# A change to a kernel

A Trainium2 kernel in Tile for eight cores. Each change is traced through the code before it is run; then its result is given, and at the end why.

## The reference

~~~python
import math
import jax, jax.numpy as jnp
from jax import lax
import numpy as np
D_MODEL = 2048
BATCH = 1
SEQ = 256
DEPTH = 2
N_MIXERS = 2
N_S5 = (DEPTH + 1) // 2
N_CONV = DEPTH // 2
S5_GROUP = 16
S5_GROUPS = D_MODEL // S5_GROUP
S5_STATE = 64
S5_CHUNK = 128
DT_MIN = 1e-3
DT_MAX = 1e-1
CONV_WIDTH = 31
D_FF = ((8 * D_MODEL + 3 * 256 - 1) // (3 * 256)) * 256
ALPHA = (2 * DEPTH) ** 0.25
BETA = (8 * DEPTH) ** -0.25
LN_EPS = 1e-5
N_MOD = 6
kernel_name = 'hybrid_s5_conformer_conv_deepnorm_adaln'
def layer_norm(x, g, b):
    xf = x.astype(jnp.float32)
    mu = jnp.mean(xf, axis=-1, keepdims=True)
    xc = xf - mu
    var = jnp.mean(xc * xc, axis=-1, keepdims=True)
    return (xc * lax.rsqrt(var + LN_EPS) * g.astype(jnp.float32) + b.astype(jnp.float32)).astype(x.dtype)
def _ssm_combine(e1, e2):
    a1, b1 = e1
    a2, b2 = e2
    return a1 * a2, a2 * b1 + b2
def s5_mixer(u, lam_re, lam_im, log_dt, b_re, b_im, c_re, c_im, d_skip, w_glu):
    f32 = jnp.float32
    bsz, seq, d = u.shape
    lam = lax.complex(lam_re.astype(f32), lam_im.astype(f32))
    dt = jnp.exp(log_dt.astype(f32))[:, None]
    a_bar = jnp.exp(lam * dt)
    b_mat = lax.complex(b_re.astype(f32), b_im.astype(f32))
    b_bar = ((a_bar - 1.0) / lam)[..., None] * b_mat
    c_mat = lax.complex(c_re.astype(f32), c_im.astype(f32))
    steps = jnp.arange(1, S5_CHUNK + 1, dtype=f32)[:, None, None]
    a_pow = jnp.exp(lam * dt * steps)
    a_elems = jnp.broadcast_to(a_bar, (bsz, S5_CHUNK, S5_GROUPS, S5_STATE))
    n_chunks = seq // S5_CHUNK
    u_chunks = u.astype(f32).reshape(bsz, n_chunks, S5_CHUNK, S5_GROUPS, S5_GROUP)
    u_chunks = jnp.transpose(u_chunks, (1, 0, 2, 3, 4))
    def chunk_step(h0, u_c):
        bu = jnp.einsum('btgi,gpi->btgp', u_c.astype(jnp.complex64), b_bar)
        _, h_local = lax.associative_scan(_ssm_combine, (a_elems, bu), axis=1)
        h = h_local + a_pow[None] * h0[:, None]
        y_c = jnp.real(jnp.einsum('btgp,gip->btgi', h, c_mat))
        return h[:, -1], y_c
    h_init = jnp.zeros((bsz, S5_GROUPS, S5_STATE), jnp.complex64)
    _, y = lax.scan(chunk_step, h_init, u_chunks)
    y = jnp.transpose(y, (1, 0, 2, 3, 4)).reshape(bsz, seq, d)
    y = jax.nn.gelu(y + d_skip.astype(f32) * u.astype(f32)).astype(u.dtype)
    vg = y @ w_glu
    return vg[..., :d] * jax.nn.sigmoid(vg[..., d:])
def conv_mixer(u, w_pw1, w_dw, b_dw, g_norm, b_norm, w_pw2):
    d = u.shape[-1]
    ab = u @ w_pw1
    v = ab[..., :d] * jax.nn.sigmoid(ab[..., d:])
    v = lax.conv_general_dilated(
        v, w_dw[:, None, :], window_strides=(1,),
        padding=((CONV_WIDTH - 1, 0),),
        dimension_numbers=('NWC', 'WIO', 'NWC'),
        feature_group_count=d) + b_dw
    v = layer_norm(v, g_norm, b_norm)
    return jax.nn.silu(v) @ w_pw2
def swiglu_ffn(u, w_gu, w_down):
    gu = u @ w_gu
    g, v = jnp.split(gu, 2, axis=-1)
    return (jax.nn.silu(g) * v) @ w_down
def setup_float32(seed: int = 0) -> dict:
    key = jax.random.key(0)
    ks = jax.random.split(key, 24)
    f32 = jnp.float32
    D, G, P, I, F, W = D_MODEL, S5_GROUPS, S5_STATE, S5_GROUP, D_FF, CONV_WIDTH
    nrm = lambda k, shape, s: jax.random.normal(k, shape, f32) * s
    n_idx = jnp.arange(P, dtype=f32)
    return {
        'x': nrm(ks[0], (BATCH, SEQ, D), 1.0),
        'c': nrm(ks[1], (BATCH, D), 1.0),
        'ada_w': nrm(ks[2], (DEPTH, D, N_MOD * D), 0.1 * D ** -0.5),
        'ada_b': nrm(ks[3], (DEPTH, N_MOD * D), 0.01),
        'ln_g': 1.0 + nrm(ks[4], (DEPTH, 2, D), 0.01),
        'ln_b': nrm(ks[5], (DEPTH, 2, D), 0.01),
        's5_lam_re': -0.5 + nrm(ks[6], (N_S5, G, P), 0.01),
        's5_lam_im': math.pi * n_idx + nrm(ks[7], (N_S5, G, P), 0.01),
        's5_log_dt': jax.random.uniform(ks[8], (N_S5, G), f32, math.log(DT_MIN), math.log(DT_MAX)),
        's5_b_re': nrm(ks[9], (N_S5, G, P, I), (2 * I) ** -0.5),
        's5_b_im': nrm(ks[10], (N_S5, G, P, I), (2 * I) ** -0.5),
        's5_c_re': nrm(ks[11], (N_S5, G, I, P), (2 * P) ** -0.5),
        's5_c_im': nrm(ks[12], (N_S5, G, I, P), (2 * P) ** -0.5),
        's5_d': nrm(ks[13], (N_S5, D), 1.0),
        's5_w_glu': nrm(ks[14], (N_S5, D, 2 * D), BETA * D ** -0.5),
        'cv_w_pw1': nrm(ks[15], (N_CONV, D, 2 * D), D ** -0.5),
        'cv_w_dw': nrm(ks[16], (N_CONV, W, D), W ** -0.5),
        'cv_b_dw': nrm(ks[17], (N_CONV, D), 0.01),
        'cv_norm_g': 1.0 + nrm(ks[18], (N_CONV, D), 0.01),
        'cv_norm_b': nrm(ks[19], (N_CONV, D), 0.01),
        'cv_w_pw2': nrm(ks[20], (N_CONV, D, D), BETA * D ** -0.5),
        'ffn_w_gu': nrm(ks[21], (DEPTH, D, 2 * F), D ** -0.5),
        'ffn_w_down': nrm(ks[22], (DEPTH, F, D), BETA * F ** -0.5),
    }
def reference_float32(x, c, ada_w, ada_b, ln_g, ln_b, s5_lam_re, s5_lam_im, s5_log_dt, s5_b_re, s5_b_im,
              s5_c_re, s5_c_im, s5_d, s5_w_glu, cv_w_pw1, cv_w_dw, cv_b_dw, cv_norm_g, cv_norm_b,
              cv_w_pw2, ffn_w_gu, ffn_w_down):
    c_act = jax.nn.silu(c)
    for i in range(DEPTH):
        mod = c_act @ ada_w[i] + ada_b[i]
        sh_m, sc_m, gt_m, sh_f, sc_f, gt_f = [m[:, None, :] for m in jnp.split(mod, N_MOD, axis=-1)]
        j = i // N_MIXERS
        h = x * (1.0 + sc_m) + sh_m
        if i % N_MIXERS == 0:
            y = s5_mixer(h, s5_lam_re[j], s5_lam_im[j], s5_log_dt[j], s5_b_re[j], s5_b_im[j],
                         s5_c_re[j], s5_c_im[j], s5_d[j], s5_w_glu[j])
        else:
            y = conv_mixer(h, cv_w_pw1[j], cv_w_dw[j], cv_b_dw[j], cv_norm_g[j], cv_norm_b[j], cv_w_pw2[j])
        x = layer_norm(ALPHA * x + (1.0 + gt_m) * y, ln_g[i, 0], ln_b[i, 0])
        h = x * (1.0 + sc_f) + sh_f
        y = swiglu_ffn(h, ffn_w_gu[i], ffn_w_down[i])
        x = layer_norm(ALPHA * x + (1.0 + gt_f) * y, ln_g[i, 1], ln_b[i, 1])
    return x
_drawn_inputs = setup_float32
def setup_float32(seed=0):
    import zlib
    import numpy as np
    out = dict(_drawn_inputs(seed))
    spreads = {}
    factors = {'ada_b': 6.92,
     'ln_g': 2.769,
     'ln_b': 2.701,
     's5_lam_re': 64.0,
     's5_lam_im': 64.0,
     's5_log_dt': 64.0,
     's5_b_re': 64.0,
     's5_b_im': 64.0,
     's5_c_re': 64.0,
     's5_c_im': 64.0,
     'cv_b_dw': 8.0,
     'cv_norm_g': 64.0,
     'cv_norm_b': 64.0}
    for name, (base, spread) in spreads.items():
        noise = np.random.default_rng([zlib.crc32(name.encode()), seed]).standard_normal(out[name].shape)
        drawn = base * np.exp(spread * noise) if base else spread * noise
        out[name] = __import__('jax').numpy.asarray(drawn.astype(out[name].dtype))
    for name, factor in factors.items():
        out[name] = (out[name] * factor).astype(out[name].dtype)
    return out
def setup_inputs():
    return {k: jnp.asarray(v).astype(jnp.bfloat16) for k, v in setup_float32(0).items()}
def reference(**inputs):
    out = reference_float32(**{k: v.astype(jnp.float32) for k, v in inputs.items()})
    return jax.tree.map(lambda v: v.astype(jnp.bfloat16), out)
~~~

## The kernel

This version passes the check below. Parts that the changes do not touch are left out, as marked.

~~~python
import math
from concourse import bass, mybir
BF = mybir.dt.bfloat16
F32 = mybir.dt.float32
I32 = mybir.dt.int32
I16 = mybir.dt.int16
ALU = mybir.AluOpType
ACTF = mybir.ActivationFunctionType
AX = mybir.AxisListType
GROUPS = [list(range(8))]
CORES = ("core_a", "core_b", "hbm")
D = 2048
SEQ = 256
FF = 5632
FL = FF // 8
W = 31
ALPHA = 4 ** 0.25
EPS = 1e-5
T8 = 8
NC_ = 32
def input_shard_spec():
    return {
# ... lines 23 to 38 left out
def kernel(tc, ins, outs):
    from contextlib import ExitStack
    with ExitStack() as es:
        es.enter_context(tc.manual_schedule(engines={mybir.EngineType.PE, mybir.EngineType.Pool, mybir.EngineType.DVE, mybir.EngineType.Activation}))
        _kernel(tc, ins, outs, es)
def _kernel(tc, ins, outs, es):
    nc = tc.nc
    V, S, G, PE, SP = nc.vector, nc.scalar, nc.gpsimd, nc.tensor, nc.sync
# ... lines 47 to 51 left out
    def ct(shape, dt, name):
        return cpool.tile(shape, dt, name=name, tag=name)
    def st(shape, dt, tag, bufs=2):
        return spool.tile(shape, dt, name=tag, tag=tag, bufs=bufs)
    def mmps(shape=(128, 512), dt=F32):
        return psum.tile(list(shape), dt, name="mm", tag="mm", bufs=6)
    def auxps(shape=(128, 512), dt=F32):
        return psum.tile(list(shape), dt, name="aux", tag="aux", bufs=2)
# ... lines 60 to 70 left out
    NK = 41
# ... lines 72 to 81 left out
    ZC = st([128, 2, 2, 8, 8, 2, 16], BF, "big16", 1)
# ... lines 83 to 85 left out
    V.memset(Zp[:, 0], 0.0)
    vpad = ct([128, 2, W - 1 + SEQ], BF, "vpad")
    hist = []
    AHEAD = 700 * 1024
    gate = [None]
    def wload(out, in_):
# ... lines 92 to 94 left out
        if gate[0] is not None:
            tc.add_manual_dep(d.ins, gate[0].ins.name, sync_dep, reason="exchange first")
            gate[0] = None
        for prev, n in reversed(hist):
            if ahead >= AHEAD:
                tc.add_manual_dep(d.ins, prev.ins.name, sync_dep, reason="dma queue depth")
                break
            ahead += n
        hist.append((d, size))
        return d
    dtrow = ct([8, 2], BF, "dtrow")
# ... lines 106 to 115 left out
    OFF = {}
# ... lines 117 to 120 left out
    def load_vrow():
        own = bass.ds(pid * 256, 256)
        SP.dma_start(out=vrow[0:24, :], in_=ins["ada_b"].rearrange("l (m n) -> (l m) n", m=6)[:, own].rearrange("a (j n) -> a j n", n=128))
        G.dma_start(out=vrow[24:26, :], in_=ins["s5_d"].rearrange("l (j n) -> (l j) n", n=128))
        for nm in ("ln_g", "ln_b"):
            SP.dma_start(out=vrow[OFF[nm] : OFF[nm] + 8, :], in_=ins[nm].rearrange("l t n -> (l t) n")[:, own].rearrange("a (j n) -> a j n", n=128))
        G.dma_start(out=vrow[OFF["cv_b_dw"] : OFF["cv_b_dw"] + 2, :], in_=ins["cv_b_dw"].rearrange("l (j n) -> (l j) n", n=128))
        G.dma_start(out=vrow[OFF["cv_w_dw"] : OFF["cv_w_dw"] + 62, :], in_=ins["cv_w_dw"].rearrange("l t (j n) -> (l t j) n", n=128))
    def slot():
        return wpool.tile([128, 3072], BF, name="w", tag="w", bufs=12)
    def mslot():
        return wpool.tile([128, 2048], BF, name="m", tag="m", bufs=MSLOTS)
    MSLOTS = 9
    def load_mat(src):
        ts = []
        src = src.rearrange("(k p) n -> p k n", p=128)
        for q in range(2):
            t = mslot()[:].rearrange("p (k n) -> p k n", k=8)
            for e in range(2):
                wload(t[:, 4 * e : 4 * e + 4], src[:, 8 * q + 4 * e : 8 * q + 4 * e + 4, :])
            ts.append(t)
        return lambda k, c: ts[k // 8][:, k % 8, 128 * c : 128 * c + 128]
    def load_ada(l, m):
        return load_mat(ins["ada_w"][l, :, bass.ds(pid * 256 + m * 2048, 256)])
    def load_cols(w, off):
        return load_mat(w[:, bass.ds(pid * 256 + off, 256)])
    def load_gu(l):
        ts = [slot()[:, 0:2816].rearrange("p (k n) -> p k n", k=2) for _ in range(8)]
        for parts in (((0, 0, 384), (1, 0, 448)), ((0, 384, 704), (1, 448, 704))):
            for q, t in enumerate(ts):
                for gv, a, b in parts:
                    src = ins["ffn_w_gu"][l, 256 * q : 256 * q + 256, bass.ds(pid * FL + gv * FF + a, b - a)]
                    wload(t[:, :, gv * FL + a : gv * FL + b], src.rearrange("(k p) n -> p k n", p=128))
        return ts
    def load_down(l):
        ts = []
        for q in range(4):
            t = slot()
            w = ins["ffn_w_down"][l, :, 512 * q : 512 * q + 512]
            for a, b in ((0, 3), (3, 5)):
                wload(t[:, 512 * a : 512 * b].rearrange("p (k n) -> p k n", k=b - a), w[64 + 128 * a : 64 + 128 * b].rearrange("(k p) n -> p k n", p=128))
            G.memset(t[0:64, 2560:3072], 0.0)
            wload(t[64:128, 2560:3072], w[0:64, :])
            ts.append(t)
        return ts
    SP.dma_start(out=braw[:, 0], in_=ins["s5_b_re"][0].rearrange("(a e) p i -> (e p) a i", e=2))
# ... lines 167 to 190 left out
    V.tensor_tensor(out=lrt[:], in0=lam[:], in1=dt[:].unsqueeze(1).broadcast_to([128, 2, 8]), op=ALU.mult)
    bK = [128, NK, 8]
    tA, tB_, tC = (slot()[:].bitcast(F32) for _ in range(3))
    v3 = lambda t, i: t[:, 328 * i : 328 * i + 328].rearrange("p (k a) -> p k a", a=8)
    angr, Emag, ang, nr = (v3(tA, i) for i in range(4))
    sn, cs = v3(tB_, 0), v3(tB_, 1)
    MAGIC = 12582912.0
    CW1 = 6.28125
    CW2 = 2 * math.pi - CW1
    PI_ = 3.1415925
# ... lines 201 to 204 left out
        V.tensor_tensor(out=ang[:, k], in0=lrt[:, 1, :].unsqueeze(1).broadcast_to(sh_), in1=kb, op=ALU.mult)
        yield
        V.tensor_scalar(out=nr[:, k], in0=ang[:, k], scalar1=1.0 / (2 * math.pi), scalar2=MAGIC, op0=ALU.mult, op1=ALU.add)
        yield
        V.tensor_scalar(out=nr[:, k], in0=nr[:, k], scalar1=MAGIC, scalar2=None, op0=ALU.subtract)
        yield
        V.scalar_tensor_tensor(out=ang[:, k], in0=nr[:, k], scalar=-CW1, in1=ang[:, k], op0=ALU.mult, op1=ALU.add)
        yield
        V.scalar_tensor_tensor(out=ang[:, k], in0=nr[:, k], scalar=-CW2, in1=ang[:, k], op0=ALU.mult, op1=ALU.add)
        yield
        V.tensor_scalar(out=ang[:, k], in0=ang[:, k], scalar1=PI_, scalar2=-PI_, op0=ALU.min, op1=ALU.max)
    def tables_b(a, b):
        k = slice(a, b)
        S.activation(cs[:, k], ang[:, k], ACTF.Sin, scale=0.5)
        S.activation(sn[:, k], ang[:, k], ACTF.Sin)
        S.activation(cs[:, k], cs[:, k], ACTF.Square)
        V.tensor_scalar(out=cs[:, k], in0=cs[:, k], scalar1=-2.0, scalar2=1.0, op0=ALU.mult, op1=ALU.add)
    V.tensor_tensor(out=angr, in0=lrt[:, 0, :].unsqueeze(1).broadcast_to(bK), in1=kvi[:].unsqueeze(2).broadcast_to(bK), op=ALU.mult)
# ... lines 223 to 226 left out
    V.tensor_tensor(out=den[:], in0=lam[:], in1=lam[:], op=ALU.mult)
    next(ta)
    rden = ct([128, 8], F32, "rden")
    V.tensor_tensor(out=rden[:], in0=den[:, 0], in1=den[:, 1], op=ALU.add)
# ... lines 231 to 234 left out
    V.tensor_tensor(out=rl[:], in0=lam[:], in1=rden[:].unsqueeze(1).broadcast_to([128, 2, 8]), op=ALU.mult)
    next(ta)
    ch = ct([128, 16], F32, "ch")
    V.tensor_scalar(out=ch[:], in0=psc[:, 0:16], scalar1=0.5, scalar2=None, op0=ALU.mult)
    next(ta, None)
    cact = ct([128, 16], BF, "cact")
    V.scalar_tensor_tensor(out=cact[:], in0=cth[:], scalar=1.0, in1=ch[:], op0=ALU.add, op1=ALU.mult)
    tables_b(0, 9)
    pw = ct([128, 2, 9, 8], F32, "pw")
    V.tensor_tensor(out=pw[:, 1], in0=Emag[:, 0:9, :], in1=sn[:, 0:9, :], op=ALU.mult)
    V.tensor_tensor(out=pw[:, 0], in0=Emag[:, 0:9, :], in1=cs[:, 0:9, :], op=ALU.mult)
# ... lines 246 to 257 left out
    V.tensor_tensor(out=tcf[:, 0], in0=ai1, in1=rl[:, 1], op=ALU.mult)
    V.tensor_scalar(out=am1[:], in0=pw[:, 0, 1, :], scalar1=1.0, scalar2=None, op0=ALU.subtract)
    V.tensor_tensor(out=cf[:, 1], in0=ai1, in1=rl[:, 0], op=ALU.mult)
    V.tensor_tensor(out=cf[:, 0], in0=am1[:], in1=rl[:, 0], op=ALU.mult)
    V.tensor_tensor(out=tcf[:, 1], in0=am1[:], in1=rl[:, 1], op=ALU.mult)
    V.tensor_tensor(out=cf[:, 0], in0=cf[:, 0], in1=tcf[:, 0], op=ALU.add)
    V.tensor_tensor(out=cf[:, 1], in0=cf[:, 1], in1=tcf[:, 1], op=ALU.subtract)
# ... lines 265 to 270 left out
    V.tensor_tensor(out=tB[0], in0=braw[:, 0], in1=cr_, op=ALU.mult)
    V.tensor_tensor(out=tB[2], in0=braw[:, 1], in1=cr_, op=ALU.mult)
    V.tensor_tensor(out=tB[1], in0=braw[:, 1], in1=ci_, op=ALU.mult)
    V.tensor_tensor(out=tB[3], in0=braw[:, 0], in1=ci_, op=ALU.mult)
    V.tensor_tensor(out=Bb[:, 0], in0=tB[0], in1=tB[1], op=ALU.subtract)
    V.tensor_tensor(out=Bb[:, 1], in0=tB[2], in1=tB[3], op=ALU.add)
    def cmul(dst, pk, x, E, ri, two, h=None):
        aa = slice(0, 8) if h is None else slice(4 * h, 4 * h + 4)
        sZ = [128, 8, aa.stop - aa.start, 16]
        pbc = lambda q: pwx[:, q, pk : pk + 8, aa]
        xbc = lambda q: x[:, q, aa].unsqueeze(1).broadcast_to(sZ)
        E.tensor_tensor(out=two[:, 0, :, aa], in0=pbc(0), in1=xbc(ri), op=ALU.mult)
        E.tensor_tensor(out=two[:, 1, :, aa], in0=pbc(1), in1=xbc(1 - ri), op=ALU.mult)
        for e in range(2):
            pp = slice(64 * e, 64 * e + 64)
            f = lambda t: t.rearrange("p k a i -> p (k a) i") if h is None else t
            E.tensor_tensor(out=f(dst[pp, ri, :, aa, e]), in0=f(two[pp, 0, :, aa]), in1=f(two[pp, 1, :, aa]), op=ALU.subtract if ri == 0 else ALU.add)
    Cc = ct([128, 2, 8, 16], BF, "Cc")
    ps = auxps((128, 2, 2, 128), BF)
# ... lines 290 to 292 left out
    for ri in range(2):
        for e in range(2):
            pp = slice(64 * e, 64 * e + 64)
            src = ps[pp, ri].rearrange("p h (a e o) -> p (h a) e o", a=4, e=2)[:, :, e, :]
            S.copy(Cc[pp, ri], src)
            S.mul(Cp[pp, ri, :, e], src, 1.0 - 2.0 * ri)
    ps = auxps()
    PE.matmul(ps[:, 0:128], lhsT=vrow[:], rhs=ident[:], start=True, stop=True)
    vec = ct([128, 128], F32, "vec")
    S.copy(vec[:], ps[:, 0:128])
    def vcol(nm, idx=0):
        return vec[:, OFF[nm] + 2 * idx : OFF[nm] + 2 * idx + 2]
    mods = [ct([128, 6, 2], F32, f"mod{l}") for l in range(2)]
    def gemv_mm(w):
        ps = auxps()
        for j in range(2):
            for k in range(16):
                PE.matmul(ps[:, j : j + 1], lhsT=w(k, j), rhs=cact[:, k : k + 1], start=(k == 0), stop=(k == 15))
        return ps
    def gemv_add(l, m, ps):
        V.tensor_tensor(out=mods[l][:, m, :], in0=ps[:, 0:2], in1=vec[:, 12 * l + 2 * m : 12 * l + 2 * m + 2], op=ALU.add)
        return mods[l][:, m, :]
    def gemv(l, m, w):
        return gemv_add(l, m, gemv_mm(w))
    def plus1(t, name, scale=1.0):
        r = ct([128, 2], F32, name)
        V.tensor_scalar(out=r[:], in0=t, scalar1=1.0, scalar2=scale, op0=ALU.add, op1=ALU.mult)
        return r
    def gb(l, which, sc1, sh, name):
        g = ct([128, 2], F32, name + "g")
        b = ct([128, 2], F32, name + "b")
        V.tensor_tensor(out=g[:], in0=vcol("ln_g", 2 * l + which), in1=sc1[:], op=ALU.mult)
        V.tensor_tensor(out=b[:], in0=vcol("ln_b", 2 * l + which), in1=sc1[:], op=ALU.mult)
        V.tensor_tensor(out=b[:], in0=b[:], in1=sh, op=ALU.add)
        return g, b
    env = {}
    H = 128
    FM = 266
    class Exchange:
        def __init__(self, tiles):
            self.t = tiles
            self.inc = {}
            self.cm = tc.collective(replica_groups=GROUPS, shared_outs=[t[:] for t in tiles], sems=len(tiles))
            self.cc = self.cm.__enter__()
        def trigger(self, i, in_, pattern="R p f -> S p R f"):
            kw = {"repeat": pattern} if pattern.startswith("R p f") else {"rearrange": pattern}
            self.inc[i] = self.cc.remote_dma_broadcast_einops(self.t[i][:], in_, remote_sem=self.cc.sems[i], **kw)
        def wait(self, i):
            self.cc.wait_inc(self.cc.sems[i], self.inc[i], acquire=[self.t[i][:]])
        def send(self, i, in_):
            self.trigger(i, in_)
            self.wait(i)
        def close(self):
            self.cm.__exit__(None, None, None)
    def square_of(z):
        sq = st([128, 2, H], F32, "sq")
        S.activation(sq[:], z, ACTF.Square)
        return sq
    def stats_mm(z, sq, dst):
        ps = auxps()
        for q, n, t in ((0, 2, z), (2, 1, sq[:])):
            for j in range(2):
                PE.matmul(ps[:, q : q + n], lhsT=t[:, j, :], rhs=invd[:, 0:n], start=(j == 0), stop=(j == 1))
        V.tensor_copy(dst, ps[:, 0:3])
    def token_stats(all_f32):
        mq = st([128, 3], F32, "smq", 4)
        env["arrived"] = V.tensor_reduce(out=mq[:], in_=all_f32.rearrange("p r f -> p f r"), axis=AX.X, op=ALU.add)
        w = st([128, 1], F32, "nw")
        y = st([128, 1], F32, "ny", 4)
        V.scalar_tensor_tensor(out=w[:], in0=mq[:, 0:1], scalar=mq[:, 1:2], in1=mq[:, 2:3], op0=ALU.mult, op1=ALU.add)
        V.tensor_scalar(out=w[:], in0=w[:], scalar1=0.0, scalar2=EPS, op0=ALU.max, op1=ALU.add)
        G.tensor_tensor(out=y[:], in0=w[:], in1=mhalf[:], op=ALU.pow)
        return y[:], mq[:, 1:2]
    def spread_dg(y, neg):
        dg = st([128, 2, H], F32, "dg")
        V.tensor_scalar(out=dg[:, 0, :], in0=identf[:], scalar1=y, scalar2=None, op0=ALU.mult)
        V.tensor_scalar(out=dg[:, 1, :], in0=identf[:], scalar1=y, scalar2=neg, op0=ALU.mult, op1=ALU.mult)
        return dg
    def spread_mm(dg):
        ps = auxps()
        PE.matmul(ps[:, 0:256], lhsT=onesf[:], rhs=dg[:].rearrange("p a t -> p (a t)"), start=True, stop=True)
        ab = st([128, 2, H], F32, "ab", 3)
        S.copy(ab[:], ps[:, 0:256].rearrange("p (a t) -> p a t", a=2))
        return ab
    def spread(y, neg):
        return spread_mm(spread_dg(y, neg))
    def new_msg(gp, bp, hf):
        msg = st([128, FM], I16, "msg")
        if hf == 0:
            m = msg[:, 0:260].bitcast(BF).rearrange("p (j n) -> p j n", j=2)
            V.tensor_copy(m[:, :, 128], gp[:])
            V.tensor_copy(m[:, :, 129], bp[:])
        else:
            V.memset(msg[:, 0:260].rearrange("p (j n) -> p j n", j=2)[:, :, 128:130], 0)
        return msg
    def fill_msg(msg, z, gp):
        for j in range(2):
            V.tensor_scalar(out=msg[:, 130 * j : 130 * j + 128].bitcast(BF), in0=z[:, j, :], scalar1=gp[:, j : j + 1], scalar2=None, op0=ALU.mult)
    def mstat(t):
        return t[..., 260:266].bitcast(F32)
    def zk(zall, hf, k):
        r, j = divmod(k, 2)
        n = 130 if hf == 0 else 128
        return zall[:, r, 130 * j : 130 * j + n].bitcast(BF)
    def ztiles(t="gz"):
        return [st([128, 8, FM], I16, f"{t}{h}", 1) for h in range(2)]
    def ytiles():
        return [st([128, 8, 256], BF, f"gy{h}", 1) for h in range(2)]
    def alpha_gb(l, which, name):
        g = ct([128, 2], F32, name + "ga")
        b = ct([128, 2], F32, name + "ba")
        V.tensor_scalar(out=g[:], in0=vcol("ln_g", 2 * l + which), scalar1=ALPHA, scalar2=None, op0=ALU.mult)
        V.tensor_scalar(out=b[:], in0=vcol("ln_b", 2 * l + which), scalar1=ALPHA, scalar2=None, op0=ALU.mult)
        return g, b
    def ln_own(z, ab, g, b):
        sh_ = [128, 2, H]
        t = st(sh_, F32, "lnt")
        ax = st(sh_, F32, "ax")
        V.tensor_tensor(out=t[:], in0=z[:], in1=ab[:, 0, :].unsqueeze(1).broadcast_to(sh_), op=ALU.mult)
        V.tensor_tensor(out=t[:], in0=t[:], in1=ab[:, 1, :].unsqueeze(1).broadcast_to(sh_), op=ALU.add)
        for j in range(2):
            S.activation(ax[:, j, :], t[:, j, :], ACTF.Identity, scale=g[:, j : j + 1], bias=b[:, j : j + 1])
        return ax
    def fold2(ps, ab, ex):
        sh_ = [128, 2, H]
        t = st(sh_, F32, "ft", 3)
        V.tensor_tensor(out=t[:], in0=ps[:, :, 0:128], in1=ab[:, 0, :].unsqueeze(1).broadcast_to(sh_), op=ALU.mult)
        for q in range(2):
            V.scalar_tensor_tensor(out=t[:, q, :], in0=ab[:, 1, :], scalar=ex[:, q, 0:1], in1=t[:, q, :], op0=ALU.mult, op1=ALU.add)
        return t
    def exb(l, n):
        return ct([128, n, 2, 2], F32, l)
    def pair_ps(w=130):
        return mmps()[:, 0 : 2 * w].rearrange("p (q n) -> p q n", q=2)
    def ffn(l, gu, dn, zall, sts, z_in, out_stage, hooks, side=lambda: None, mid=None):
        ga, ba = alpha_gb(l, 0, f"f{l}")
        ex = exb(f"fex{l}", 6)
        abs_, hids = [], []
        for hf in range(2):
            n = 130 if hf == 0 else 128
            hid = st([128, 6, H], BF, "hid", 2)
            hids.append(hid)
            V.memset(hid[0:64, 5, :], 0.0)
            sg = st([128, 6, H], BF, "sg", 2)
            tvs = {}
            ab = None
            def gu_tile(i):
                p = pair_ps()
                if i < 5:
                    for gv in range(2):
                        c0 = gv * (FL + 64) + 128 * i
                        for k in range(16):
                            PE.matmul(p[:, gv, 0:n], lhsT=gu[k // 2][:, k % 2, c0 : c0 + 128], rhs=zk(zall[hf], hf, k), start=(k == 0), stop=(k == 15))
                else:
                    for k in range(16):
                        PE.matmul(p[:, 0, 0:n], lhsT=gu[k // 2][:, k % 2, 640:768], rhs=zk(zall[hf], hf, k), start=(k == 0), stop=(k == 15))
                return p
            def epi(i, p):
                if hf == 0:
                    if i < 5:
                        V.tensor_copy(ex[:, i], p[:, :, 128:130])
                    else:
                        V.tensor_copy(ex[:, 5, 0], p[:, 0, 128:130])
                if i < 5:
                    t = fold2(p, ab, ex[:, i])
                    S.activation(sg[0:64, i], t[64:128, 0, :], ACTF.Silu, bias=ex[64:128, i, 0, 1:2])
                    S.activation(sg[64:128, (i - 1) % 6], t[0:64, 0, :], ACTF.Silu, bias=ex[0:64, i, 0, 1:2])
                    tvs[i] = t[:, 1, :]
                    for c in [i - 1] * (i > 0):
                        V.scalar_tensor_tensor(out=hid[:, c, :], in0=tvs[c], scalar=ex[:, c, 1, 1:2], in1=sg[:, c], op0=ALU.add, op1=ALU.mult)
                else:
                    t = st([128, H], F32, "ftm")
                    V.tensor_tensor(out=t[:], in0=p[:, 0, 0:128], in1=ab[:, 0, :], op=ALU.mult)
                    V.scalar_tensor_tensor(out=t[:], in0=ab[:, 1, :], scalar=ex[:, 5, 0, 0:1], in1=t[:], op0=ALU.mult, op1=ALU.add)
                    S.activation(sg[64:128, 4], t[0:64], ACTF.Silu, bias=ex[0:64, 5, 0, 1:2])
                    V.scalar_tensor_tensor(out=hid[64:128, 5, :], in0=t[64:128], scalar=ex[64:128, 5, 0, 1:2], in1=sg[64:128, 5], op0=ALU.add, op1=ALU.mult)
                    V.scalar_tensor_tensor(out=hid[:, 4, :], in0=tvs[4], scalar=ex[:, 4, 1, 1:2], in1=sg[:, 4], op0=ALU.add, op1=ALU.mult)
            p0 = gu_tile(0)
            ab = spread(*sts[hf])
            abs_.append(ab)
            epi(0, p0)
            if hf == 0 and 0 in hooks:
                hooks[0]()
            side()
            for i in range(1, 6):
                epi(i, gu_tile(i))
                if hf == 0 and i in hooks:
                    hooks[i]()
                side()
        pin, out = ytiles(), ztiles()
        X = Exchange(pin + out)
        def down(hf, between={}):
            pout = st([128, 8, 2, H], BF, "pout", 2)
            for q in range(4):
                p = mmps()
                for a in range(4):
                    for k in range(6):
                        PE.matmul(p[:, 128 * a : 128 * a + 128], lhsT=dn[q][:, 512 * k + 128 * a : 512 * k + 128 * a + 128], rhs=hids[hf][:, k, :], start=(k == 0), stop=(k == 5))
                dst = pout[:, 2 * q : 2 * q + 2].rearrange("p r j t -> p r (j t)").rearrange("p r n -> p (r n)")
                if q % 2 == 0:
                    V.tensor_copy(dst, p[:])
                else:
                    S.copy(dst, p[:])
                if q in between:
                    between[q]()
            X.trigger(hf, pout[:].rearrange("p r j t -> p r (j t)"), "R p S f -> S p R f")
        zs = [None, None]
        parts = [None, None]
        def residual(hf):
            X.wait(hf)
            zs[hf] = collect(pin[hf], axs[hf], env["gtf"])
            parts[hf] = out_stage(hf, zs[hf])
        def send(hf):
            m = parts[hf]()
            X.trigger(2 + hf, m[:])
        def rest():
            X.wait(3)
            X.close()
            return token_stats(mstat(out[1]))
        down(0)
        axs = [ln_own(z_in[hf], abs_[hf], ga, ba) for hf in range(2)]
        if mid is None:
            down(1, {1: lambda: residual(0), 3: lambda: send(0)})
            X.wait(2)
            return out, [token_stats(mstat(out[0]))], zs, residual, send, rest
        down(1)
        for hf in range(2):
            residual(hf)
            send(hf)
        X.wait(2)
        mid(0, out[0], token_stats(mstat(out[0])))
        mid(1, out[1], rest())
    def collect(pin, ax, gtf1):
        p = mmps()
        for r in range(8):
            PE.matmul(p[:, 0:256], lhsT=ident[:], rhs=pin[:, r, :], start=(r == 0), stop=(r == 7))
        z = st([128, 2, H], F32, "z", 3)
        for j in range(2):
            V.scalar_tensor_tensor(out=z[:, j, :], in0=p[:, 128 * j : 128 * j + 128], scalar=gtf1[:, j : j + 1], in1=ax[:, j, :], op0=ALU.mult, op1=ALU.add)
        return z
    rho = tB_[:, 1168:1424].rearrange("p (a c) -> p a c", a=8)
    S.copy(rho, Emag[:, 8, :].unsqueeze(2).broadcast_to([128, 8, NC_]))
    G.memset(rho[:, :, 0:1], 0.0)
    cwt = [slot()[:, 0:2048].rearrange("p (q k a i) -> p q k a i", q=2, k=8, a=8) for _ in range(2)]
    cmul(CW, 1, Cc, G, 1, cwt[1])
    G.memset(vpad[:], 0.0)
    ps = auxps((128, 2, 256), BF)
    for j in range(2):
        for tb in range(2):
            PE.transpose(ps[:, j, 128 * tb : 128 * tb + 128], xtok[:, tb, 128 * j : 128 * j + 128], ident[:])
    xT = ct([128, 2, 256], BF, "xT")
    S.copy(xT[:], ps[:])
    u32 = ct([128, 2, 256], F32, "u32")
    ub = ct([128, 2, 256], BF, "ub")
    WinT = [st([128, 2, 8, 128], BF, "pout", 2) for _ in range(2)]
    wps = []
    def win_t(ri):
        for h in range(2):
            ps = mmps((128, 8, 128), BF)
            for k in range(8):
                PE.transpose(ps[:, k, :], Zp[:, ri, k, 4 * h : 4 * h + 4].rearrange("p a e i -> p (a e i)"), ident[:])
            wps.append(ps)
    cmul(Zp, 0, Bb, V, 0, st([128, 2, 8, 8, 16], BF, "gy0", 1))
    psc_ = gemv_mm(w_sc)
    win_t(0)
    psh_ = gemv_mm(w_sh)
    for h in range(2):
        S.copy(WinT[h][:, 0], wps[h][:])
    cmul(Zp, 0, Bb, V, 1, st([128, 2, 8, 8, 16], BF, "gy1", 1))
    sc1 = plus1(gemv_add(0, 1, psc_), "sc1_0")
    sh = gemv_add(0, 0, psh_)
    for j in range(2):
        V.tensor_scalar(out=ub[:, j, :], in0=xT[:, j, :], scalar1=sc1[:, j : j + 1], scalar2=sh[:, j : j + 1], op0=ALU.mult, op1=ALU.add)
    win_t(1)
    V.tensor_copy(WinT[0][:, 1], wps[2][:])
    S.copy(WinT[1][:, 1], wps[3][:])
    for _ in tables_a(9, 41):
        pass
    tables_b(9, 41)
    ubv = ub[:].rearrange("p j (c s) -> p j c s", s=T8)
    sps = [mmps((128, 2, 2, NC_)) for _ in range(4)]
    for ri in range(2):
        for h in range(2):
            for s in range(T8):
                for g4 in range(4):
                    pp = slice(32 * g4, 32 * g4 + 32)
                    PE.matmul(sps[g4][:, h, ri, :], lhsT=WinT[h][pp, ri, T8 - 1 - s, :], rhs=ubv[pp, h, :, s], start=(s == 0), stop=(s == T8 - 1))
    Ssb = tB_[:, 656 : 656 + 512].rearrange("p (r a c) -> p r a c", r=2, a=8)
    for g4 in range(4):
        dst = Ssb.rearrange("p r (h g) c -> p g h r c", g=4)[:, g4]
        if g4 % 2 == 0:
            V.tensor_copy(dst, sps[g4][:])
        else:
            S.copy(dst, sps[g4][:])
    for j in range(2):
# ... lines 588 to 602 left out
    for g4 in range(4):
        pp = slice(32 * g4, 32 * g4 + 32)
        S.copy(Mbd[pp, :, :, 32 * g4 : 32 * g4 + 32].rearrange("p h k o -> p (h k) o"),
               psMv[pp].rearrange("p h k o -> p (h k) o"))
    cosT = cs[:, 9:41, :].rearrange("p c a -> p a c")
    sinT = sn[:, 9:41, :].rearrange("p c a -> p a c")
# ... lines 609 to 612 left out
    V.tensor_tensor(out=r1, in0=Ssb[:, 0], in1=cosT, op=ALU.mult)
    V.tensor_tensor(out=r3, in0=Ssb[:, 1], in1=cosT, op=ALU.mult)
    V.tensor_tensor(out=r4, in0=Ssb[:, 0], in1=sinT, op=ALU.mult)
    V.tensor_tensor(out=r3, in0=r3, in1=r4, op=ALU.subtract)
    V.tensor_tensor(out=r1, in0=r1, in1=r2, op=ALU.add)
    Gs = tC[:, 1024:1536].rearrange("p (r a c) -> p r a c", r=2, a=8)
    fl = lambda t: t.rearrange("p a c -> p (a c)")
    V.tensor_tensor_scan(out=fl(Gs[:, 1]), data0=fl(rho), data1=fl(r3), initial=0.0, op0=ALU.mult, op1=ALU.add)
    V.tensor_tensor_scan(out=fl(Gs[:, 0]), data0=fl(rho), data1=fl(r1), initial=0.0, op0=ALU.mult, op1=ALU.add)
    q1, q2, q3, q4 = rr
    G.tensor_tensor(out=q2, in0=Gs[:, 1], in1=sinT, op=ALU.mult)
    V.tensor_tensor(out=q3, in0=Gs[:, 1], in1=cosT, op=ALU.mult)
    V.tensor_tensor(out=q1, in0=Gs[:, 0], in1=cosT, op=ALU.mult)
    V.tensor_tensor(out=q4, in0=Gs[:, 0], in1=sinT, op=ALU.mult)
    Hb = ct([128, 2, 8, NC_], BF, "Hb")
    V.tensor_tensor(out=Hb[:, 0], in0=q1, in1=q2, op=ALU.subtract)
    V.scalar_tensor_tensor(out=Hb[:, 1], in0=q3, scalar=-1.0, in1=q4, op0=ALU.mult, op1=ALU.subtract)
# ... lines 630 to 634 left out
    glu_g = load_cols(ins["s5_w_glu"][0], 2048)
    w_shf = load_ada(0, 3)
    yt = ytiles()
    X = Exchange(yt)
    ysend = ct([128, 2, 256], BF, "ysend")
    pys = []
    for h in range(2):
        py = mmps()
        pyv = py[:, 0:256].rearrange("p (c s) -> p c s", s=T8)
        pys.append((py, pyv))
        for k in range(T8):
            PE.matmul(pyv[:, :, k:T8], lhsT=Mbd[:, h, k, :], rhs=ubv[:, h, :, 0 : T8 - k], start=(k == 0), stop=False, skip_group_check=True)
    for ri, h in ((1, 0), (1, 1), (0, 0), (0, 1)):
        py, pyv = pys[h]
        for j in range(T8):
            for g4 in range(4):
                gp = 4 * h + g4
                PE.matmul(
                    pyv[32 * g4 : 32 * g4 + 32, 1:NC_, j],
                    lhsT=CW[:, ri, j, gp].rearrange("p e o -> p (e o)"),
                    rhs=Hb[:, ri, gp, 0 : NC_ - 1],
                    start=False, stop=(j == T8 - 1 and ri == 0), skip_group_check=True,
                )
    for h in range(2):
        py, pyv = pys[h]
        y = st([128, 256], F32, "ft", 3)
        V.scalar_tensor_tensor(out=y[:], in0=u32[:, h, :], scalar=vcol("s5_d")[:, h : h + 1], in1=py[:, 0:256], op0=ALU.mult, op1=ALU.add)
        S.activation(ysend[:, h, :], y[:], ACTF.Gelu_apprx_tanh)
        X.trigger(h, ysend[:, h, :])
    hg = plus1(gemv_add(0, 2, psg_), "hg0", 0.5)
    sc = gemv_add(0, 4, psf_)
    X.wait(0)
    X.wait(1)
    X.close()
    sh = gemv(0, 3, w_shf)
    g1, b1 = gb(0, 0, plus1(sc, "sc1_0f"), sh, "gb0f")
    glu = [[pair_ps(128) for j in range(2)] for hf in range(2)]
    def glu_mm(hf, j, jj, first, last):
        for q, w in enumerate((glu_v, glu_g)):
            for r in range(8):
                PE.matmul(glu[hf][j][:, q, :], lhsT=w(2 * r + jj, j), rhs=yt[jj][:, r, 128 * hf : 128 * hf + 128], start=(first and r == 0 and q == 0), stop=(last and r == 7), skip_group_check=True)
    zall = ztiles()
    zs, msgs, sqs = [], [], []
    def glu_epi(hf):
        z = st([128, 2, H], F32, "z", 3)
        for j in range(2):
            p = glu[hf][j]
            th = st([128, H], F32, "th")
            S.activation(th[:], p[:, 1, :], ACTF.Tanh, scale=0.5)
            V.scalar_tensor_tensor(out=th[:], in0=th[:], scalar=1.0, in1=p[:, 0, :], op0=ALU.add, op1=ALU.mult)
            V.scalar_tensor_tensor(out=z[:, j, :], in0=th[:], scalar=hg[:, j : j + 1], in1=ax0[:, j, 128 * hf : 128 * hf + 128], op0=ALU.mult, op1=ALU.add)
        zs.append(z)
    def pre_msg(hf, z, gp, bp):
        sq = square_of(z[:])
        msg = new_msg(gp, bp, hf)
        fill_msg(msg, z, gp)
        def done():
            stats_mm(z[:], sq, mstat(msg[:]))
            return msg
        return done
    def pre_send(hf, z, gp, bp):
        return pre_msg(hf, z, gp, bp)()
    X = Exchange(zall)
    for jj in range(2):
        for j in range(2):
            glu_mm(0, j, jj, jj == 0, jj == 1)
    glu_epi(0)
    for jj in range(2):
        glu_mm(1, 0, jj, jj == 0, jj == 1)
    msg = pre_send(0, zs[0], g1, b1)
    X.trigger(0, msg[:])
    for jj in range(2):
        glu_mm(1, 1, jj, jj == 0, jj == 1)
    glu_epi(1)
    msg = pre_send(1, zs[1], g1, b1)
    X.wait(0)
    sts = [token_stats(mstat(zall[0]))]
    X.trigger(1, msg[:])
    def late():
        X.wait(1)
        X.close()
        sts.append(token_stats(mstat(zall[1])))
    def mod_filler(l, m, name):
        def f():
            env[name] = gemv(l, m, load_ada(l, m))
        return f
    diag = st([128, 2, W, 128], BF, "big16", 1)
    todo = [(j, t) for j in range(2) for t in range(W)]
    def diag_some():
        for i, (j, t) in enumerate(todo[:6]):
            col = OFF["cv_w_dw"] + 2 * t + j
            if i in (1, 3):
                V.tensor_scalar(out=diag[:, j, t, :], in0=ident[:], scalar1=vec[:, col : col + 1], scalar2=None, op0=ALU.mult)
            else:
                S.mul(diag[:, j, t, :], ident[:], vec[:, col : col + 1])
        del todo[:6]
        n = env["side"] = env.get("side", 0) + 1
        if n == 6:
            env["gtf"] = plus1(gemv(0, 5, w_gtf), "gt1_0f")
        elif n == 7:
            env["sc"] = gemv(1, 1, w11)
        elif n == 8:
            sh = gemv(1, 0, w10)
            env["gb"] = gb(0, 1, plus1(env["sc"], "sc1_1"), sh, "gb1m")
        elif n == 9:
            env["gt"] = gemv(1, 2, w12)
        elif n == 10:
            env["scf"] = gemv(1, 4, w14)
    def out0(hf, z):
        return pre_msg(hf, z, *env["gb"])
    gu0, dn0 = load_gu(0), load_down(0)
    w_gtf = load_ada(0, 5)
    w11, w10, w12, w14 = (load_ada(1, m) for m in (1, 0, 2, 4))
    pw1 = [load_cols(ins["cv_w_pw1"][0], 0), load_cols(ins["cv_w_pw1"][0], 2048)]
    zall, sts, zs, residual, send, rest = ffn(0, gu0, dn0, zall, sts, zs, out0, {2: late}, diag_some)
    assert not todo
    gt, scf = env["gt"], env["scf"]
    w_shf = load_ada(1, 3)
    pw2 = load_mat(ins["cv_w_pw2"][0])
    gate[0] = env["arrived"]
    gu1 = load_gu(1)
    gt1 = plus1(gt, "gt1_1")
    ex = exb("pex", 2)
    hb = ct([128, 2], F32, "hb")
    abs_ = []
    def pw1_mm(hf, j):
        n = 130 if hf == 0 else 128
        p = pair_ps()
        for q in range(2):
            for k in range(16):
                PE.matmul(p[:, q, 0:n], lhsT=pw1[q](k, j), rhs=zk(zall[hf], hf, k), start=(k == 0), stop=(k == 15))
        return p
    def pw1_half(p, hf, j, q):
        n = 130 if hf == 0 else 128
        for k in range(16):
            PE.matmul(p[:, q, 0:n], lhsT=pw1[q](k, j), rhs=zk(zall[hf], hf, k), start=(k == 0), stop=(k == 15))
    def pw1_epi(hf, j, p):
        ab = abs_[hf]
        if hf == 0:
            V.tensor_copy(ex[:, j], p[:, :, 128:130])
            V.tensor_scalar(out=hb[:, j : j + 1], in0=ex[:, j, 1, 1:2], scalar1=0.5, scalar2=None, op0=ALU.mult)
        t = fold2(p, ab, ex[:, j])
        th = st([128, H], F32, "th")
        S.activation(th[:], t[:, 1, :], ACTF.Tanh, scale=0.5, bias=hb[:, j : j + 1])
        V.tensor_scalar(out=th[:], in0=th[:], scalar1=0.5, scalar2=0.5, op0=ALU.mult, op1=ALU.add)
        o = W - 1 + 128 * hf
        V.scalar_tensor_tensor(out=vpad[:, j, o : o + 128], in0=t[:, 0, :], scalar=ex[:, j, 0, 1:2], in1=th[:], op0=ALU.add, op1=ALU.mult)
    shf = gemv(1, 3, w_shf)
    g1, b1 = gb(1, 0, plus1(scf, "sc1_1f"), shf, "gb1f")
    xa = alpha_gb(0, 1, "x2")
    def conv_taps(pc, hf, j, a, b):
        for t in range(a, b):
            PE.matmul(pc[:, 0:128], lhsT=diag[:, j, t, :], rhs=vpad[:, j, 128 * hf + t : 128 * hf + t + 128], start=(t == 0), stop=(t == W - 1))
    def conv_mm(hf, j):
        pc = mmps()
        conv_taps(pc, hf, j, 0, W)
        return pc
    def conv_epi(cv, sq, j, pc):
        b = vcol("cv_b_dw")[:, j : j + 1]
        S.activation(sq[:, j, :], pc[:, 0:128], ACTF.Square, bias=b)
        V.tensor_scalar(out=cv[:, j, :], in0=pc[:, 0:128], scalar1=b, scalar2=None, op0=ALU.add)
    cvs, sqs = [], []
    for hf in range(2):
        cvs.append(st([128, 2, H], F32, "cv"))
        sqs.append(st([128, 2, H], F32, "sq"))
    def conv_stats(hf):
        m = st([128, 3], F32, "smsg")
        stats_mm(cvs[hf][:], sqs[hf], m[:])
        return m[:]
    def norm_b(hf, ab):
        sh_ = [128, 2, H]
        cv = cvs[hf]
        V.tensor_tensor(out=cv[:], in0=cv[:], in1=ab[:, 0, :].unsqueeze(1).broadcast_to(sh_), op=ALU.mult)
        V.tensor_tensor(out=cv[:], in0=cv[:], in1=ab[:, 1, :].unsqueeze(1).broadcast_to(sh_), op=ALU.add)
        m = st([128, 2, H], BF, "cvm")
        for j in range(2):
            S.activation(m[:, j, :], cv[:, j, :], ACTF.Silu, scale=vcol("cv_norm_g")[:, j : j + 1], bias=vcol("cv_norm_b")[:, j : j + 1])
        return m[:].rearrange("p j t -> p (j t)")
    def res_mm(hf):
        X.wait(2 + hf)
        p = [mmps(), mmps()]
        for j in range(2):
            for k in range(16):
                PE.matmul(p[j][:, 0:128], lhsT=pw2(k, j), rhs=cvt[hf][:, k // 2, 128 * (k % 2) : 128 * (k % 2) + 128], start=(k == 0), stop=(k == 15))
        return p
    def res(hf, p):
        z = st([128, 2, H], F32, "z", 3)
        for j in range(2):
            V.scalar_tensor_tensor(out=z[:, j, :], in0=p[j][:, 0:128], scalar=gt1[:, j : j + 1], in1=axs[hf][:, j, :], op0=ALU.mult, op1=ALU.add)
        zs.append(z)
        return pre_msg(hf, z, g1, b1)
    pp = pair_ps()
    pw1_half(pp, 0, 0, 0)
    abs_.append(spread(*sts[0]))
    pw1_half(pp, 0, 0, 1)
    pw1_epi(0, 0, pp)
    residual(1)
    pp = pw1_mm(0, 1)
    pw1_epi(0, 1, pp)
    pc = mmps()
    conv_taps(pc, 0, 0, 0, 16)
    send(1)
    conv_taps(pc, 0, 0, 16, W)
    conv_epi(cvs[0], sqs[0], 0, pc)
    conv_epi(cvs[0], sqs[0], 1, conv_mm(0, 1))
    m = conv_stats(0)
    sts.append(rest())
    ct_ = [st([128, 8, 3], F32, f"cst{h}", 1) for h in range(2)]
    cvt = ytiles()
    zout = ztiles("hz")
    X = Exchange(ct_ + cvt + zout)
    X.trigger(0, m)
    pp = pw1_mm(1, 0)
    abs_.append(spread(*sts[1]))
    pp1 = pw1_mm(1, 1)
    w_gtf = load_ada(1, 5)
    dn1 = load_down(1)
    pw1_epi(1, 0, pp)
    X.wait(0)
    ns = token_stats(ct_[0][:])
    pw1_epi(1, 1, pp1)
    dg = spread_dg(*ns)
    pc0 = conv_mm(1, 0)
    ab = spread_mm(dg)
    pc1 = conv_mm(1, 1)
    conv_epi(cvs[1], sqs[1], 0, pc0)
    m = norm_b(0, ab)
    X.trigger(2, m)
    conv_epi(cvs[1], sqs[1], 1, pc1)
    X.trigger(1, conv_stats(1))
    axs = [ln_own(zs[0], abs_[0], *xa)]
    p0 = res_mm(0)
    X.wait(1)
    ns = token_stats(ct_[1][:])
    zin = zs
    zs = []
    done = res(0, p0)
    ab = spread_mm(spread_dg(*ns))
    m = norm_b(1, ab)
    msg = done()
    X.trigger(4, msg[:])
    X.trigger(3, m)
    axs.append(ln_own(zin[1], abs_[1], *xa))
    zall = zout
    def res_b():
        env["done"] = res(1, res_mm(1))
    def send_b():
        msg = env["done"]()
        X.trigger(5, msg[:])
    X.wait(4)
    sts = [token_stats(mstat(zall[0]))]
    def late():
        X.wait(5)
        X.close()
        sts.append(token_stats(mstat(zall[1])))
    def gtf_late():
        n = env["side1"] = env.get("side1", 0) + 1
        if n == 10:
            env["gtf"] = plus1(gemv(1, 5, w_gtf), "gt1_1f")
    gbo = st([128, 2, 2048], BF, "big16", 1)
    for i, nm_ in enumerate(("ln_g", "ln_b")):
        S.dma_start(out=gbo[:, i, :], in_=ins[nm_][1, 1:2, :].broadcast_to([128, 2048]))
    def out1(hf, z):
        sq = square_of(z[:])
        zb = st([128, 2, H], BF, "zb")
        for j in range(2):
            V.tensor_scalar(out=zb[:, j, :], in0=z[:, j, :], scalar1=vcol("ln_g", 3)[:, j : j + 1], scalar2=None, op0=ALU.mult)
        msg = st([128, FM], I16, "msg")
        V.memset(msg[:, 256:260], 0)
        ps = auxps((128, 256), BF)
        for j in range(2):
            PE.transpose(ps[:, 128 * j : 128 * j + 128], zb[:, j, :], ident[:])
        V.tensor_copy(msg[:, 0:256].bitcast(BF), ps[:])
        def done():
            stats_mm(z[:], sq, mstat(msg[:]))
            return msg
        return done
    def fin(hf, t, ss):
        y, neg = ss
        ot = st([128, 8, 256], BF, "pout", 2)
        pf = [mmps((128, 2, 256)) for _ in range(4)]
        row = lambda i, c: gbo[:, i, 512 * c : 512 * c + 512].rearrange("p (r n) -> p r n", n=256)
        dm = st([128, 128], BF, "dm")
        S.mul(dm[:], ident[:], neg)
        for c in range(4):
            PE.matmul(pf[c][:], lhsT=ident[:], rhs=t[:, 2 * c : 2 * c + 2, 0:256].bitcast(BF), start=True, stop=False)
        for c in range(4):
            PE.matmul(pf[c][:], lhsT=dm[:], rhs=row(0, c), start=False, stop=True)
        for c in range(4):
            rr = slice(2 * c, 2 * c + 2)
            if c % 2 == 0:
                S.activation(ot[:, rr], pf[c][:], ACTF.Copy, scale=y)
            else:
                V.scalar_tensor_tensor(out=ot[:, rr], in0=pf[c][:], scalar=y, in1=row(1, c), op0=ALU.mult, op1=ALU.add)
                r0 = slice(2 * c - 2, 2 * c)
                V.tensor_tensor(out=ot[:, r0], in0=ot[:, r0], in1=row(1, c - 1), op=ALU.add)
                rr = slice(2 * c - 2, 2 * c + 2)
                (S if hf == 1 and c == 3 else SP).dma_start(out=outs[0][0, 128 * hf : 128 * hf + 128, 512 * c - 512 : 512 * c + 512].rearrange("p (r n) -> p r n", n=256), in_=ot[:, rr])
    ffn(1, gu1, dn1, zall, sts, zs, out1, {0: res_b, 1: send_b, 4: late}, gtf_late, mid=fin)
~~~

## The check

Each version is built for the chip and then run in the instruction-level simulator with its race detector on. The run must end, and the outputs must be finite and agree with the reference within bounds. A version can fail by a data race, a semaphore race, a deadlock, NaN or inf, wrong values, a read of memory that it has not written, or a refusal by the build. The simulator fills memory that was never written with NaN and refuses most reads of bytes that still belong to an earlier tile. Tile gives a tile its slot at its first write; tiles of one tag take their slots in the order in which the code first writes them, while other ready work may be reordered; a deadlock over slots is found when the kernel is built.

## Change 1, to the kernel above

~~~diff
--- before.py
+++ after.py
@@ -427,7 +427,7 @@
     def ffn(l, gu, dn, zall, sts, z_in, out_stage, hooks, side=lambda: None, mid=None):
         ga, ba = alpha_gb(l, 0, f"f{l}")
         ex = exb(f"fex{l}", 6)
-        abs_, hids = [], []
+        abs_, hids, dgs = [], [], {}
         for hf in range(2):
             n = 130 if hf == 0 else 128
             hid = st([128, 6, H], BF, "hid", 2)
@@ -436,10 +436,12 @@
             sg = st([128, 6, H], BF, "sg", 2)
             tvs = {}
             ab = None
-            def gu_tile(i):
+            def gu_tile(i, mid=lambda: None):
                 p = pair_ps()
                 if i < 5:
                     for gv in range(2):
+                        if gv == 1:
+                            mid()
                         c0 = gv * (FL + 64) + 128 * i
                         for k in range(16):
                             PE.matmul(p[:, gv, 0:n], lhsT=gu[k // 2][:, k % 2, c0 : c0 + 128], rhs=zk(zall[hf], hf, k), start=(k == 0), stop=(k == 15))
@@ -467,9 +469,9 @@
                     S.activation(sg[64:128, 4], t[0:64], ACTF.Silu, bias=ex[0:64, 5, 0, 1:2])
                     V.scalar_tensor_tensor(out=hid[64:128, 5, :], in0=t[64:128], scalar=ex[64:128, 5, 0, 1:2], in1=sg[64:128, 5], op0=ALU.add, op1=ALU.mult)
                     V.scalar_tensor_tensor(out=hid[:, 4, :], in0=tvs[4], scalar=ex[:, 4, 1, 1:2], in1=sg[:, 4], op0=ALU.add, op1=ALU.mult)
-            p0 = gu_tile(0)
-            ab = spread(*sts[hf])
-            abs_.append(ab)
+            dg = dgs[hf] if hf in dgs else spread_dg(*sts[hf])
+            p0 = gu_tile(0, lambda: abs_.append(spread_mm(dg)))
+            ab = abs_[hf]
             epi(0, p0)
             if hf == 0 and 0 in hooks:
                 hooks[0]()
@@ -478,6 +480,8 @@
                 epi(i, gu_tile(i))
                 if hf == 0 and i in hooks:
                     hooks[i]()
+                    if len(sts) == 2 and not dgs:
+                        dgs[1] = spread_dg(*sts[1])
                 side()
         pin, out = ytiles(), ztiles()
         X = Exchange(pin + out)
@@ -776,11 +780,11 @@
         t = fold2(p, ab, ex[:, j])
         th = st([128, H], F32, "th")
         S.activation(th[:], t[:, 1, :], ACTF.Tanh, scale=0.5, bias=hb[:, j : j + 1])
-        V.tensor_scalar(out=th[:], in0=th[:], scalar1=0.5, scalar2=0.5, op0=ALU.mult, op1=ALU.add)
-        o = W - 1 + 128 * hf
-        V.scalar_tensor_tensor(out=vpad[:, j, o : o + 128], in0=t[:, 0, :], scalar=ex[:, j, 0, 1:2], in1=th[:], op0=ALU.add, op1=ALU.mult)
-    shf = gemv(1, 3, w_shf)
-    g1, b1 = gb(1, 0, plus1(scf, "sc1_1f"), shf, "gb1f")
+        def gate_():
+            V.tensor_scalar(out=th[:], in0=th[:], scalar1=0.5, scalar2=0.5, op0=ALU.mult, op1=ALU.add)
+            o = W - 1 + 128 * hf
+            V.scalar_tensor_tensor(out=vpad[:, j, o : o + 128], in0=t[:, 0, :], scalar=ex[:, j, 0, 1:2], in1=th[:], op0=ALU.add, op1=ALU.mult)
+        return gate_
     xa = alpha_gb(0, 1, "x2")
     def conv_taps(pc, hf, j, a, b):
         for t in range(a, b):
@@ -827,13 +831,14 @@
     pw1_half(pp, 0, 0, 0)
     abs_.append(spread(*sts[0]))
     pw1_half(pp, 0, 0, 1)
-    pw1_epi(0, 0, pp)
+    pw1_epi(0, 0, pp)()
     residual(1)
     pp = pw1_mm(0, 1)
-    pw1_epi(0, 1, pp)
+    gate_v = pw1_epi(0, 1, pp)
     pc = mmps()
     conv_taps(pc, 0, 0, 0, 16)
     send(1)
+    gate_v()
     conv_taps(pc, 0, 0, 16, W)
     conv_epi(cvs[0], sqs[0], 0, pc)
     conv_epi(cvs[0], sqs[0], 1, conv_mm(0, 1))
@@ -849,18 +854,17 @@
     pp1 = pw1_mm(1, 1)
     w_gtf = load_ada(1, 5)
     dn1 = load_down(1)
-    pw1_epi(1, 0, pp)
+    gate_v = pw1_epi(1, 0, pp)
     X.wait(0)
     ns = token_stats(ct_[0][:])
-    pw1_epi(1, 1, pp1)
-    dg = spread_dg(*ns)
-    pc0 = conv_mm(1, 0)
-    ab = spread_mm(dg)
-    pc1 = conv_mm(1, 1)
-    conv_epi(cvs[1], sqs[1], 0, pc0)
+    gate_v()
+    ab = spread_mm(spread_dg(*ns))
+    gate_v = pw1_epi(1, 1, pp1)
     m = norm_b(0, ab)
+    gate_v()
     X.trigger(2, m)
-    conv_epi(cvs[1], sqs[1], 1, pc1)
+    conv_epi(cvs[1], sqs[1], 0, conv_mm(1, 0))
+    conv_epi(cvs[1], sqs[1], 1, conv_mm(1, 1))
     X.trigger(1, conv_stats(1))
     axs = [ln_own(zs[0], abs_[0], *xa)]
     p0 = res_mm(0)
~~~

### Trace

1. The diff, hunk by hunk.
- `ffn` head: adds a Python dict `dgs`.
- `gu_tile`: gains a `mid` callback, called between the `gv == 0` and `gv == 1` matmul groups of a pair bank (tag "mm").
- Start of each half: `spread` is split. `spread_dg` (tag "dg") runs before `gu_tile(0)`, and `spread_mm` (tags "aux", "ab") runs inside it.
- Hook loop: once `sts` has two entries, `dgs[1]` is made early.
- `pw1_epi`: its last two DVE writes (`th`, `vpad`) move into a returned `gate_`. The same hunk deletes `shf = gemv(1, 3, w_shf)` and `g1, b1 = gb(1, 0, plus1(scf, "sc1_1f"), shf, "gb1f")`.
- Layer 1, first half: `gate_v()` for (0, 1) runs after `send(1)`.
- Layer 1, second half: gates, spread and convolutions are reordered.

2. `gu_tile` with `mid`. Does the spread matmul break an open accumulation? For i = 0, the 16 matmuls into `p[:, 0, 0:n]` end with `stop=(k == 15)`. Then `PE.matmul(ps[:, 0:256], lhsT=onesf[:] ...)` writes an "aux" tile, and two live PSUM tiles never share a bank. Group `gv == 1` follows with its own start. That start clears the written-bits of the bank, not the data, and group 0 is complete by then. At `p[:, 0, 0:130]` and `p[:, 1, 0:130]` the columns are disjoint. For i = 1..5 the default `mid` does nothing. The parameter hides the outer `mid` only inside `gu_tile`, so `if mid is None` further down still sees the `ffn` argument.

3. Names in `ffn`. Does `epi` see the right `ab`? `ab = abs_[hf]` comes before `epi(0, p0)`. The lambda appends once per half, giving lengths 1 then 2, so the index matches. `dg` is bound before the lambda runs, in the same iteration.

4. Early `dgs[1]`. Does it read statistics before they exist, or run out of "dg" slots? In the first `ffn`, `sts` holds one entry until `hooks[2]`, where `late` waits, closes and appends. The test then gives `spread_dg(*sts[1])`. At i = 1 there is no hook, and at i = 3, 4 and 5 there is none either. In the second `ffn`, hook 1 leaves one entry and hook 4 makes it two. Hook 0 lies outside the test. Tag "dg" has 2 buffers: the half-0 tile takes one, and its reader is the matmul in `gu_tile(0)`, already issued; `dgs[1]` takes the other. Nothing else writes "dg" until the half-1 matmul. `y` comes from tag "ny" with 4 buffers, and its write by `G.tensor_tensor(... op=ALU.pow)` precedes the reading DVE instructions as a tracked dependency. No cycle: that Pool operation needs only `w` and `mhalf`.

5. `gate_` for (0, 1). Who reads `vpad[:, 1, ...]` before it is written? `conv_taps(pc, 0, 0, 0, 16)` and `conv_taps(pc, 0, 0, 16, W)` use j = 0 only, written by the immediate `pw1_epi(0, 0, pp)()`. `conv_mm(0, 1)` comes after `gate_v()`. Between epilogue and gate, `send(1)` calls the stored `done`, which uses "aux" and `msg`, so the held "ft" tile (3 buffers) and "th" tile (2 buffers) do not block anything. The closure keeps its own `t`, `th`, `hf` and `j`.

6. Second half. `gate_v = pw1_epi(1, 0, pp)` holds one "ft" and one "th". `token_stats` uses "smq", "nw" and "ny". The gate runs, then the spread, then `pw1_epi(1, 1, pp1)` takes the next "ft" and "th". `norm_b(0, ab)` takes "cvm" and rewrites `cvs[0]`, whose earlier readers (`stats_mm`) are in program order. The second gate writes `vpad[:, 1, 158:286]`. Only then come `conv_mm(1, 0)`, reading columns 128 to 285, and `conv_mm(1, 1)`. At t = 30 the read is 158:286, fully written. "mm" pressure falls: `pp` and `pp1` are drained before the convolutions allocate. `ab` has 3 buffers: `abs_[0]`, `abs_[1]` and this one. The next spread finds a free slot: `norm_b(0, ab)`, the reader of this one, comes earlier, and so does `axs = [ln_own(zs[0], abs_[0], *xa)]`, the reader of `abs_[0]`. Triggers 0, 2, 1 and the waits keep an order identical on all cores.

7. The deleted lines. Are `shf`, `g1` and `b1` made again? The hunk offsets settle whether an addition is hidden: the `pw1_epi` hunk goes 776 to 780 with 11 lines each side, and the next starts at 827 to 831, still +4. Nothing was inserted between. The remaining hunks contain no `gb(1, 0` and no `gemv(1, 3`. In the kernel the only other assignment to these names is `g1, b1 = gb(0, 0, plus1(sc, "sc1_0f"), sh, "gb0f")`, in the layer-0 GLU section.

8. Does Python stop on this? No. `g1` and `b1` remain bound in `_kernel`, and `res` closes over that scope: `return pre_msg(hf, z, g1, b1)`. The tiles "gb0fg" and "gb0fb" come from `ct`, with tags of their own, so the bytes are intact: no stale-slot read and no NaN. `scf` is computed but no longer used. `w_shf = load_ada(1, 3)` still writes two "m" slots that nothing reads; on the printed lines each is released after its writes, so the 9-slot rotation advances. `mods[1][:, 3]` is never written, and `gb` was its only reader.

9. Effect. `fill_msg` scales each layer-1 post-mixer `z` by `gp`, and `new_msg` sends `gp` and `bp` as columns 128 and 129. The FFN therefore sees the normalized value times `ln_g[0,0]*(1+sc_f of layer 0)` plus the layer-0 shift, where the reference uses `ln_g[1,0]`, `ln_b[1,0]` and layer 1's `sc_f`, `sh_f`. The residual still uses `alpha_gb(l, 0, ...)` with l = 1, so only the FFN branch is wrong.

10. Is the difference small enough to hide? `silu(c)` has rms near 0.6 and `ada_w` has scale 0.1·D^-0.5, giving about 0.06. `ada_b` has scale 0.01·6.92, about 0.07. One modulation has spread near 0.09, and two independent layers differ by about 0.13. The normalization gain is near 2.77, so the FFN input is wrong by roughly a tenth per channel, in a random pattern. With input scale about 2.8, `silu(g)*v` is of order 4 and the down projection of order 2, against a residual of about 1.41·2.77 ≈ 3.9. An error near a fifth of the FFN term gives roughly a tenth of the output, everywhere. bf16 rounding is far below that. The exact bounds are not given, but this error is systematic.

11. Weighing. The reordering of spread, gates and convolutions holds on slots, banks and dependencies. The certain fault on every schedule is the lost layer-1 FFN modulation, whose names silently resolve to layer 0's. The run should end with finite output that disagrees with the reference. The remaining doubt is only how wide the bounds are.

Verdict before the run: it gives wrong values (chance of passing: 4 in 100).

### Result

The version gave wrong values.

~~~text
AssertionError: relative error 1.149435e-01 > 2e-2
assert 0.11494345906695728 < 0.02
~~~

## Trying a fix

Steps 7 to 10 found this fault: with the layer-1 `shf` and `g1, b1` lines deleted, `pre_msg(hf, z, g1, b1)` uses layer 0's tiles. The relative error 0.1149 against 2e-2 fits step 10's tenth. Both lines must return before `res`; their old place is known to build.

~~~diff
--- before.py
+++ after.py
@@ -786,4 +786,6 @@
             V.scalar_tensor_tensor(out=vpad[:, j, o : o + 128], in0=t[:, 0, :], scalar=ex[:, j, 0, 1:2], in1=th[:], op0=ALU.add, op1=ALU.mult)
         return gate_
+    shf = gemv(1, 3, w_shf)
+    g1, b1 = gb(1, 0, plus1(scf, "sc1_1f"), shf, "gb1f")
     xa = alpha_gb(0, 1, "x2")
     def conv_taps(pc, hf, j, a, b):
~~~

The message and both of its extra columns again carry layer 1's scale and shift, written before `res` reads them. The matmuls and the small constant tiles return where the passing kernel had them, so neither the "aux" rotation nor the SBUF total exceeds that kernel's. The moved gates, spreads and convolutions stay. A smaller numerical fault behind the large error remains possible, but the printed order shows none. Chance of passing: 95 in 100.

The patched version passed the check.

The pass confirms that restoring the two lines cures the wrong values, and that the simulator accepts the moved gates, spreads and convolutions together. No run tested those hunks singly, and the patched version was not run on a chip. The patch adds no ordering and gives up only the deletion of the two lines.

## Why change 1 failed

The deciding rule is Python's, not the chip's: a closure reads whatever its name is bound to when it is called. Before the change the rebinding from `gb(1, 0, ...)` ran between the GLU messages, the last printed use of layer 0's `g1` and `b1`, and the first call of `res`, and nothing else made `res` read layer 1's tiles. A chip would run the same instructions on the same wrong operands, so the wrong result is not the checker's alone (not run).

The trace in hindsight. Step 7 decided it: the equal hunk offsets show that nothing was reinserted between those hunks, and the only other assignment of `g1` and `b1` is layer 0's. Step 8 added that `res` reads that binding without an error.

Step 6 gives a reason that does not explain its "pressure falls": in the old order, too, `pw1_epi(1, 0, pp)` and `pw1_epi(1, 1, pp1)` both came before `pc0 = conv_mm(1, 0)`, so both tiles were drained, in the order of the code, before either convolution's tile was allocated. What changes in the convolutions is that `conv_mm(1, 1)` now comes after the epilogue of `conv_mm(1, 0)`, so the code no longer holds `pc0` and `pc1` together.

Step 9 is incomplete in "plus the layer-0 shift": by `gb` the offset is `ln_b[0,0]*(1+sc_f)` plus that shift.

Step 10 rested on an estimate, and its doubt about the bounds is settled by the run. The patched version keeps the reordered spreads, gates and convolutions, so the check accepts them, as steps 2 to 6 argued; that says nothing about a chip.

To carry over. When a hunk deletes an assignment, look for an earlier binding of the same name and for later reads of it, inside closures too: if the name is still bound, Python raises no error, and the kernel can build and use the earlier values.
